# A change to a kernel

A Trainium2 kernel in Tile. Each change is traced through the code before it is run; then its result is given, and at the end why.

## The inputs

From the reference program:

~~~python
D_MODEL = 1024
BATCH = 1
SEQ = 256
DEPTH = 1
HEAD_DIM = 64
ROT_DIM = HEAD_DIM // 4
ROPE_THETA = 500000.0
QBLK = 128
DA_HEADS = 4
DA_V_DIM = 2 * HEAD_DIM
DA_QK_W = DA_HEADS * 2 * HEAD_DIM
DA_V_W = DA_HEADS * DA_V_DIM
DIL_PAIRS = ((128, 1), (512, 4), (2048, 16))
DIL_GROUPS = len(DIL_PAIRS)
DIL_HEADS = 8
DIL_W = DIL_HEADS * HEAD_DIM
IN_COLS = 2 * DA_QK_W + DA_V_W + 3 * DIL_GROUPS * DIL_W + 2 * D_MODEL
N_EXPERTS = 32
TOP_K = 4
D_FF = D_MODEL
SWIGLU_ALPHA = 1.702
SWIGLU_LIMIT = 7.0
MOE_BLK = 128
DN_ALPHA = (2 * DEPTH) ** 0.25
DN_BETA = (8 * DEPTH) ** -0.25
EPS = 1e-5
kernel_name = "hybrid_diffattn_dilated_moe_deepnorm"
_drawn_inputs = setup_inputs
def setup_inputs(seed: int = 0) -> dict:
    key = jax.random.key(seed)
    ks = jax.random.split(key, 24)
    f32 = jnp.float32
    L = DEPTH
    def nrm(k, shape, scale):
        return jax.random.normal(k, shape, f32) * scale
    return {
        "x": nrm(ks[0], (BATCH, SEQ, D_MODEL), 1.0),
        "w_in": nrm(ks[1], (L, D_MODEL, IN_COLS), D_MODEL ** -0.5),
        "b_gate": nrm(ks[2], (L, 2 * D_MODEL), 0.02),
        "lam_q1": nrm(ks[3], (L, HEAD_DIM), 0.1),
        "lam_k1": nrm(ks[4], (L, HEAD_DIM), 0.1),
        "lam_q2": nrm(ks[5], (L, HEAD_DIM), 0.1),
        "lam_k2": nrm(ks[6], (L, HEAD_DIM), 0.1),
        "subln_g": 1.0 + nrm(ks[7], (L, DA_V_DIM), 0.02),
        "w_oa": nrm(ks[8], (L, DA_V_W, D_MODEL), DA_V_W ** -0.5),
        "w_ob": nrm(ks[9], (L, DIL_W, D_MODEL), DIL_W ** -0.5),
        "w_o": nrm(ks[10], (L, D_MODEL, D_MODEL), DN_BETA * D_MODEL ** -0.5),
        "ln1_g": 1.0 + nrm(ks[11], (L, D_MODEL), 0.02),
        "ln1_b": nrm(ks[12], (L, D_MODEL), 0.02),
        "w_router": nrm(ks[13], (L, D_MODEL, N_EXPERTS), D_MODEL ** -0.5),
        "b_router": nrm(ks[14], (L, N_EXPERTS), 0.01),
        "w_gu": nrm(ks[15], (L, N_EXPERTS, D_MODEL, 2 * D_FF), D_MODEL ** -0.5),
        "b_gu": nrm(ks[16], (L, N_EXPERTS, 2 * D_FF), 0.02),
        "w_down": nrm(ks[17], (L, N_EXPERTS, D_FF, D_MODEL), DN_BETA * D_FF ** -0.5),
        "b_down": nrm(ks[18], (L, N_EXPERTS, D_MODEL), 0.02),
        "ln2_g": 1.0 + nrm(ks[19], (L, D_MODEL), 0.02),
        "ln2_b": nrm(ks[20], (L, D_MODEL), 0.02),
    }
def setup_inputs(seed=0):
    import zlib
    import numpy as np
    out = dict(_drawn_inputs(seed))
    spreads = {}
    factors = {'b_gate': 7.744,
     'lam_q1': 4.492,
     'lam_k1': 3.65,
     'lam_q2': 8.0,
     'subln_g': 5.358,
     'b_router': 4.492,
     'b_gu': 8.0,
     'b_down': 6.44,
     'ln2_g': 2.835,
     'ln2_b': 2.949}
    for name, (base, spread) in spreads.items():
        noise = np.random.default_rng([zlib.crc32(name.encode()), seed]).standard_normal(out[name].shape)
        drawn = base * np.exp(spread * noise) if base else spread * noise
        out[name] = __import__('jax').numpy.asarray(drawn.astype(out[name].dtype))
    for name, factor in factors.items():
        out[name] = (out[name] * factor).astype(out[name].dtype)
    return out
~~~

## The kernel

This version passes the check below. Parts that the changes do not touch are left out, as marked.

~~~python
from contextlib import ExitStack
import concourse.bass as bass
import concourse.tile as tile
from concourse import mybir
from concourse._compat import with_exitstack
F32 = mybir.dt.float32
F32R = mybir.dt.float32r
BF = mybir.dt.bfloat16
I32 = mybir.dt.int32
U32 = mybir.dt.uint32
AF = mybir.ActivationFunctionType
OP = mybir.AluOpType
AX = mybir.AxisListType
PSUM = bass.MemoryType.PSUM
T = 256
D = 1024
NE = 32
ALPHA = 2.0 ** 0.25
EPS = 1e-5
# ... lines 20 to 23 left out
NST = 2
C_ID, C_TRI, C_IO0, C_IO1 = 0, 128, 256, 384
# ... lines 26 to 33 stand in the diff
    nc = tc.nc
    def bcast(ap):
        return bass.AP(tensor=ap.tensor, offset=ap.offset, ap=[[0, 128]] + [list(a) for a in ap.ap])
# ... lines 37 to 43 stand in the diff
        nc.sync.dma_start(xt[:, k:k + 2], x_t[:, k:k + 2])
        nc.sync.dma_start(w0[:, k * 512:k * 512 + 1024], wmix[0, :, k * 512:k * 512 + 1024])
    cst = cp.tile([128, NCONST], F32)
    nc.sync.dma_start(cst, consts)
    ident = cst[:, C_ID:C_ID + 128]
    mhalf = cst[:, C_NH:C_NH + 1]
    x1 = xp.tile([128, 2, D], F32)
    def wchunk(i):
        if i == 0:
            return w0
        w = ringa.tile([128, 4096], F32, tag="slot", name="w")
        nc.sync.dma_start(w, wmix[i])
        return w
    tri = cp.tile([128, 128], BF)
    nc.vector.tensor_copy(tri, cst[:, C_TRI:C_TRI + 128])
    ones = cp.tile([128, 128], BF)
    nc.vector.memset(ones, 1.0)
# ... lines 61 to 76 stand in the diff
        nc.scalar.copy(h, src)
        nc.vector.tensor_tensor(l, src, h.bitcast(F32), op=OP.subtract)
    for k in range(8):
        split(xh[:, k], xl[:, k], xt[:, k])
    lsum = cp.tile([128, 4], F32)
    scr = sc.tile([128, 64], F32, tag="ya", name="scr")
    pending = []
    def product(ah, al, w, kk, n, outs):
        def go(k0, first, last):
            wv = w.rearrange("p (k n) -> p k n", k=kk)
            for k in range(kk):
                if k == kk * 3 // 4:
                    while pending:
# ... lines 90 to 92 left out
                    h = ws.tile([128, 512], F32R, tag="wh", name="wh")
                    l = ws.tile([128, 512], F32R, tag="wl", name="wl")
# ... lines 95 to 103 left out
    def proj(i):
        acc = [ps1.tile([128, 512], F32, tag="acc", name="acc", bufs=4) for _ in range(2)]
# ... lines 106 to 108 left out
    def proj_qk(i):
        acc = proj(i)
# ... lines 111 to 127 left out
                p = ps1.tile([128, 4, 128], F32, tag="tp", name="tp", bufs=2)
# ... lines 129 to 133 left out
    def proj_v(i):
        acc = proj(i)
# ... lines 136 to 144 left out
    nc.sync.dma_start(lamt.rearrange("p a d -> p (a d)"), bcast(lam))
    nc.sync.dma_start(slg, bcast(subln))
    va = proj_v(2)
    for j in range(2):
        nc.vector.tensor_tensor_reduce(scr, lamt[:, 2 * j], lamt[:, 2 * j + 1], scale=1.0, scalar=0.0,
                                       op0=OP.mult, op1=OP.add, accum_out=lsum[:, j:j + 1])
    nc.scalar.activation(lsum[:, 0:2], lsum[:, 0:2], AF.Exp)
    nc.vector.tensor_scalar(lsum[:, 2:3], lsum[:, 0:1], lsum[:, 1:2], LAMBDA_INIT, op0=OP.subtract, op1=OP.add)
# ... lines 153 to 160 stand in the diff
        for c in range(2):
            s = ps1.tile([128, 2, T], F32, tag="s", name="s", bufs=2)
            rs = slice(c * 64, c * 64 + 64)
            for t in range(2):
                nc.tensor.matmul(s[:, t], qa[rs, h, t * 128:t * 128 + 128], ka[rs, h, :], start=True, stop=True)
            for t in range(2):
                i = 2 * c + t
                nc.vector.tensor_tensor_reduce(e[:, c, t], s[:, t], msk[:, t, 0:256], scale=1.0, scalar=-3e38,
                                               op0=OP.add, op1=OP.max, accum_out=st[:, i:i + 1])
        nc.vector.tensor_scalar(st[:, 4:8], st[:, 0:4], -0.125, None, op0=OP.mult)
# ... lines 171 to 178 left out
        p = ps1.tile([128, 2, 2, 128], F32, tag="tp", name="tp", bufs=2)
# ... lines 180 to 194 left out
        nc.vector.tensor_scalar(sq[:, 2:4], sq[:, 0:2], 1.0 / 128, EPS, op0=OP.mult, op1=OP.add)
        nc.gpsimd.tensor_tensor(sq[:, 4:6], sq[:, 2:4], mhalf.to_broadcast([128, 2]), op=OP.pow)
        p2 = ps1.tile([128, 2, 128], F32, tag="tp", name="tp", bufs=2)
        for t in range(2):
            nc.vector.scalar_tensor_tensor(ya[:, t], o[:, t], sq[:, 4 + t:5 + t], slg, op0=OP.mult, op1=OP.mult)
            nc.tensor.transpose(p2[:, t], ya[:, t], ident)
        split(yah[:, h], yal[:, h], p2.rearrange("p a b -> p (a b)"))
    qg, kg, vg = [], [], []
    for g in range(3):
# ... lines 204 to 211 stand in the diff
            ts = slice(t * 128, t * 128 + 128)
            ss = [ps1.tile([128, 512], F32, tag="s", name="s", bufs=2) for _ in range(2)]
            for g, cs, ks in ((0, slice(0, 256), slice(0, 256)), (1, slice(256, 384), ts), (2, slice(384, 512), ts)):
                for j in range(2):
                    rs = slice(j * 64, j * 64 + 64)
                    nc.tensor.matmul(ss[j][:, cs], qg[g][rs, c, ts], kg[g][rs, c, ks], start=True, stop=True)
            eT = []
            for j in range(2):
                e = sc.tile([128, 512], F32, tag="e", name="ed", bufs=2)
                st = sc.tile([128, 4], F32, tag="std", name="std", bufs=3)
                nc.vector.tensor_tensor_reduce(e, ss[j], msk[:, t, 256:768], scale=1.0, scalar=-3e38,
                                               op0=OP.add, op1=OP.max, accum_out=st[:, 0:1])
                nc.vector.tensor_scalar(st[:, 1:2], st[:, 0:1], -0.125, None, op0=OP.mult)
                nc.scalar.activation(e, e, AF.Exp, bias=st[:, 1:2], scale=0.125, accum_out=st[:, 2:3])
                nc.vector.reciprocal(st[:, 3:4], st[:, 2:3])
                nc.vector.tensor_scalar(e, e, st[:, 3:4], None, op0=OP.mult)
                p = ps1.tile([128, 4, 128], F32, tag="tp", name="tp", bufs=2)
                for k in range(4):
                    nc.tensor.transpose(p[:, k], e[:, k * 128:k * 128 + 128], ident)
                eT.append(sc.tile([128, 4, 128], F32, tag="pT", name="eT"))
                nc.scalar.copy(eT[j], p)
            for k in range(4):
                v = (vg[0][:, 0], vg[0][:, 1], vg[1][:, t], vg[2][:, t])[k]
                for j in range(2):
# ... lines 236 to 258 stand in the diff
        for k in ks:
            for c in cs:
                h, l = alloc(k, c)
                split(h, l, wv[:, k, c * 512:c * 512 + 512])
                out[k, c] = (h, l)
        return out
    def three(o, ah, al, hl, k, t, first, last):
        ts = slice(t * 128, t * 128 + 128)
        nc.tensor.matmul(o, ah[:, k, ts], hl[0], start=first, stop=False)
        nc.tensor.matmul(o, ah[:, k, ts], hl[1], start=False, stop=False)
        nc.tensor.matmul(o, al[:, k, ts], hl[0], start=False, stop=last)
    def fresh(k, c):
        h = ws.tile([128, 512], F32R, tag="wh", name="wh")
        l = ws.tile([128, 512], F32R, tag="wl", name="wl")
        return h, l
    def accs():
        return [[ps1.tile([128, 512], F32, tag="acc", name="acc", bufs=4) for _ in range(2)] for _ in range(2)]
# ... lines 276 to 283 stand in the diff
            for k in range(4):
                hl = pieces(w, [k], [c], fresh)[k, c]
                for t in range(2):
                    three(acc[t][c], yh, yl, hl, k, t, k == 0, k == 3)
            for t in range(2):
                g = gates[:, t, 2 * b + c]
                nc.vector.scalar_tensor_tensor(g, g, 1.0, acc[t][c], op0=OP.add, op1=OP.mult)
                if b == 1:
                    nc.vector.tensor_tensor(g, g, gates[:, t, c], op=OP.add)
                    p = ps1.tile([128, 4, 128], F32, tag="tp", name="tp", bufs=2)
                    for k in range(4):
                        nc.tensor.transpose(p[:, k], g[:, k * 128:k * 128 + 128], ident)
                    h = mh[:, 4 * c:4 * c + 4, t * 128:t * 128 + 128]
# ... lines 297 to 446 stand in the diff
        e = bass.ds(nc.sync.value_load(idx, min_val=0, max_val=NE - 1), 1)
        return [w[e].rearrange("o p f -> (o p) f") for w in EW]
    def fetch(w, s, n, parts=1):
        for i in range(parts):
            sl = slice(i * n // parts, (i + 1) * n // parts)
            nc.sync.dma_start(w[:, sl], s[:, sl])
    filled = [0]
    def fill():
        i = filled[0]
        filled[0] += 1
        if i >= len(ITEMS):
            return
        if ITEMS[i] == "norm":
            norm_table(i)
            return
        j, c = ITEMS[i]
        if c == 0:
            src[j] = sources(j, order[0:1, j:j + 1] if j >= NST else None)
        n = 4112 if c == 0 else 4096
# ... lines 466 to 490 stand in the diff
                nc.tensor.transpose(p[:, t], og[:, t], ident)
            nc.scalar.copy(ogT, p)
# ... lines 493 to 499 stand in the diff
                for t in range(2):
                    nc.tensor.matmul(p[:, i, 0:n], x1[:, t, (k + i) * 128:(k + i) * 128 + 128], oh[:, t, 0:n],
                                     start=t == 0, stop=t == 1)
# ... lines 503 to 509 stand in the diff
        return bias
    def expert_in(ws_, xg, b, n, act, done):
        g = psg.tile([128, 512], F32, tag="gu", name="gu")
# ... lines 513 to 519 stand in the diff
            if done and k % 4 == 3:
                done()
# ... lines 522 to 537 stand in the diff
            nc.vector.scalar_tensor_tensor(act[:, 4 * n:4 * n + 4], h[:, :, 1], 1.0, sg, op0=OP.add, op1=OP.mult)
        later(2, flip)
    def expert_out(ws_, act, ogT, done):
        d = psg.tile([128, 512], F32, tag="gu", name="dn")
# ... lines 542 to 545 left out
                                 start=k == 0, stop=k == 7)
        for k in range(8):
# ... lines 548 to 554 stand in the diff
                                  for n in range(2)])
    y = psy.tile([128, 2, 2, 512], F32)
    touched = set()
    def add_to_y(lhs, rhs, t, n):
        nc.tensor.matmul(y[:, t, n], lhs, rhs, start=(t, n) not in touched, stop=False, skip_group_check=True)
        touched.add((t, n))
    def cols(a, k, j):
        return [a[:, k + t, j:j + 1] for t in range(2)]
    def io(b):
        return cst[:, C_IO0 + 128 * b:C_IO0 + 128 * b + 128]
    key = cp.tile([128, NE], F32)
    col = cp.tile([NE, 4], F32)
# ... lines 567 to 592 left out
    def sort_b():
# ... lines 594 to 598 left out
    def gates_of_four():
# ... lines 600 to 603 left out
        for t in range(2):
            nc.vector.tensor_scalar(gw[:, t], gw[:, t], gs[:, 4 + t:5 + t], None, op0=OP.mult)
            nc.vector.tensor_tensor(eq[:, t], eq[:, t], gw[:, t][:, :, None].to_broadcast([128, 4, NE]), op=OP.mult)
            nc.vector.tensor_reduce(rg[:, 2 + t], eq[:, t].rearrange("p j e -> p e j"), axis=AX.X, op=OP.add)
    def sort_c():
        p = psm.tile([NE, 4, 128], F32, tag="m", name="prt")
        for j in range(4):
            nc.tensor.transpose(p[:, j], rg[:, j], ident)
        nc.vector.tensor_copy(rgT, p)
    def sort_d():
        p = psm.tile([128, 4, NE], F32, tag="m", name="prs")
        for j in range(4):
# ... lines 616 to 626 stand in the diff
        for m in range(1, 4):
            nc.gpsimd.tensor_scalar(ov[:, 2], ov[:, 0], 64.0 * m, None, op0=OP.is_gt)
            nc.gpsimd.tensor_tensor(ov[:, 1], ov[:, 1], ov[:, 2], op=OP.add)
        nc.gpsimd.memset(cums, 0.0)
        nc.gpsimd.tensor_copy(cums[:, 0, 1:], ov[:, 1])
        for m in range(5):
            s = 1 << m
            a, b = cums[:, m % 2], cums[:, (m + 1) % 2]
            nc.gpsimd.tensor_copy(b[:, 1:1 + s], a[:, 1:1 + s])
# ... lines 636 to 679 stand in the diff
                later(2, lambda t=t, n=n: (add_to_y(rgT[:, 2 + t], bdn[:, n * 512:n * 512 + 512], t, n),
# ... lines 681 to 697 stand in the diff
                residual()
            if n == 1 and j + 1 < NE:
                prepare(j + 1)
        for b in range(nb):
            w6 = [chunks.get((j, c)) for c in range(6)]
            expert_out(w6, acts[b], ogTs[b], fill if b == nb - 1 else None)
    drain()
    lnt = chunks["norm"]
# ... lines 706 to 714 stand in the diff
            nc.vector.tensor_scalar(sel[:, 1], cum[:, 0:NE], cnt, -64.0, op0=OP.subtract, op1=OP.mult)
            nc.vector.tensor_tensor(sel[:, 1], sel[:, 1], cap, op=OP.add)
            for i, row in enumerate([oc[:, 0], sel[:, 1], rgs[:, 0], rgs[:, 1], rgs[:, 2], rgs[:, 3]]):
                nc.vector.tensor_tensor_reduce(sel[:, 2], sel[:, 0], row, scale=1.0, scalar=0.0, op0=OP.mult,
                                               op1=OP.add, accum_out=val[:, i:i + 1])
            nc.vector.tensor_copy(ei, val[:, 0:1])
            for t in range(2):
                nc.vector.tensor_scalar(val[:, 2 + t:3 + t], val[:, 2 + t:3 + t], val[:, 1:2], None, op0=OP.subtract)
            sr = sources(NE, ei[0:1, 0:1])
# ... lines 724 to 739 stand in the diff
            expert_out(w6, act, ogT, None)
            drain()
            nc.vector.tensor_scalar(cnt, cnt, 1.0, None, op0=OP.add)
    for t in range(2):
        stt = cp.tile([128, 2, 6], F32, tag="bns", name="bns", bufs=2)
        mv = cp.tile([128, 4], F32, tag="mv", name="mv", bufs=2)
        for c in range(2):
            nc.vector.bn_stats(stt[:, c], y[:, t, c])
        norm_end(stt, mv)
        hs = [x1[:, t, c * 512:c * 512 + 512] for c in range(2)]
        gb = [(lnt[:, c * 512:c * 512 + 512], lnt[:, D + c * 512:D + c * 512 + 512]) for c in range(2)]
# ... lines 751 to 768 left out
def _layout(inputs):
# ... lines 770 to 789 left out
    bias = inputs["b_gu"][0].reshape(NE, 2, 8, 128).transpose(0, 3, 2, 1).reshape(NE, 128, 16)
# ... lines 791 to 793 left out
    dn = inputs["w_down"][0].reshape(NE, 2, 4, 128, D).transpose(1, 0, 3, 2, 4).reshape(2, NE, 128, 4096)
# ... lines 795 to 802 left out
    c[:, C_IOE:C_IOE + NE] = p[:NE]
# ... lines 804 to 806 left out
    for t in range(2):
        c[:, C_CC + 16 * t:C_CC + 16 * t + 16] = np.concatenate([cos[t], cos[t]], axis=1)
        c[:, C_SS + 16 * t:C_SS + 16 * t + 16] = np.concatenate([-sin[t], sin[t]], axis=1)
    e = np.arange(NE)
    key = (31 - e) + np.where(e < NST, 65536.0 * (NST - e), 0.0)
    c[:, C_KEY:C_KEY + NE] = key
    c[:NE, C_KEYC] = key
# ... lines 814 to 819 stand in the diff
    m = np.full((2, 128, 768), NEG, np.float32)
    q = order.reshape(2, 128, 1)
    k = order.reshape(1, 1, T)
    m[:, :, 0:256][k <= q] = 0.0
    m[:, :, 256:512][(k <= q) & (q - k <= 128)] = 0.0
    ks = order.reshape(2, 1, 128)
    m[:, :, 512:640][(ks <= q) & ((q - ks) % 4 == 0)] = 0.0
    m[:, :, 640:768][(ks <= q) & ((q - ks) % 16 == 0)] = 0.0
    a["masks"] = m.transpose(1, 0, 2)
    return a, order
_ARGS = ["x_tok", "x_t", "wmix", "b_gate", "lam", "subln", "ln", "lnc", "w_r", "b_r", "wg0", "wg1", "wg2", "wg3", "wd0",
         "wd1", "b_down", "consts", "masks"]
def kernel(**inputs):
# ... lines 833 to 838 left out
    for name in _ARGS:
        a = np.ascontiguousarray(laid[name])
        arrays[f"in_{name}_dram"] = a
        args.append(nc.dram_tensor(f"in_{name}_dram", a.shape, mybir.dt.from_np(a.dtype), kind="ExternalInput").ap())
    args.append(nc.dram_tensor("out_0_dram", (2, 128, D), F32, kind="ExternalOutput").ap())
# ... lines 844 to 850 left out
~~~

## The check

Each version is built for the chip and then run in the instruction-level simulator with its race detector on. The run must end, and the outputs must be finite and agree with the reference within bounds. A version can fail by a data race, a semaphore race, a deadlock, NaN or inf, wrong values, a read of memory that it has not written, or a refusal by the build. The simulator fills memory that was never written with NaN and refuses most reads of bytes that still belong to an earlier tile. Tile gives a tile its slot at its first write; tiles of one tag take their slots in the order in which the code first writes them, while other ready work may be reordered; a deadlock over slots is found when the kernel is built.

## Change 1, to the kernel above

~~~diff
--- before.py
+++ after.py
@@ -26,8 +26,8 @@
 C_CC, C_SS = 512, 544
 C_KEY, C_POS, C_CAP = 576, 608, 640
 C_KEYC, C_ECOL = 672, 673
-C_NH, C_IOE, C_FOLD = 674, 675, 707
-NCONST = 739
+C_NH, C_IOE, C_FOLD, C_ONE = 674, 675, 707, 739
+NCONST = 740
 @with_exitstack
 def layer(ctx: ExitStack, tc: tile.TileContext, x_tok, x_t, wmix, b_gate, lam, subln, ln, lnc, w_r, b_r,
           wg0, wg1, wg2, wg3, wd0, wd1, b_down, consts, masks, out):
@@ -37,7 +37,7 @@
     cp = ctx.enter_context(tc.tile_pool(name="cp", bufs=1, side="left"))
     ringa = ctx.enter_context(tc.tile_pool(name="ringa", bufs=3, side="left"))
     xp = ctx.enter_context(tc.tile_pool(name="xp", bufs=1, side="right"))
-    wk0 = ctx.enter_context(tc.tile_pool(name="wk0", bufs=1, side="right"))
+    gp = ctx.enter_context(tc.tile_pool(name="gp", bufs=1, side="right"))
     xt = ringa.tile([128, 8, T], F32, tag="slot", name="xt")
     w0 = ringa.tile([128, 4096], F32, tag="slot", name="w")
     for k in range(0, 8, 2):
@@ -61,16 +61,17 @@
     mix = ExitStack()
     att = ExitStack()
     mp = mix.enter_context(tc.tile_pool(name="mp", bufs=1, side="right"))
-    ws = mix.enter_context(tc.tile_pool(name="ws", bufs=3, side="right"))
+    ws = mix.enter_context(tc.tile_pool(name="ws", bufs=4, side="right"))
     ap = att.enter_context(tc.tile_pool(name="ap", bufs=1, side="left"))
     sc = att.enter_context(tc.tile_pool(name="sc", bufs=2, side="left"))
     ps1s = ExitStack()
     ps1 = ps1s.enter_context(tc.tile_pool(name="ps1", bufs=1, space=PSUM))
     msk = ap.tile([128, 2, 768], F32)
-    bc = mp.tile([128, 2, D], F32, tag="bc", name="bgate")
-    wr = mp.tile([128, 8, NE], F32, tag="wr", name="wr")
+    wr = mp.tile([128, 8, NE], F32, name="wr")
     brow = mp.tile([128, NE], F32, name="brow")
+    csr = mp.tile([128, NE], F32, name="csr")
     wrg = mp.tile([128, 8, NE], F32, name="wrg")
+    bc = mp.tile([128, D], F32, tag="bc", name="bgate")
     xh = mp.tile([128, 8, T], F32R, tag="ah", name="xh")
     xl = mp.tile([128, 8, T], F32R, tag="al", name="xl")
     def split(h, l, src):
@@ -153,8 +154,11 @@
     neglam = lsum[:, 3:4]
     nc.vector.tensor_scalar(neglam, lsum[:, 2:3], -1.0, None, op0=OP.mult)
     nc.vector.tensor_scalar(slg, slg, 1.0 - LAMBDA_INIT, None, op0=OP.mult)
-    yah = mp.tile([128, 4, T], F32R, tag="yah", name="yah")
-    yal = mp.tile([128, 4, T], F32R, tag="yal", name="yal")
+    g0 = gp.tile([128, 4112], F32, tag="g0", name="g0")
+    g1 = gp.tile([128, 4112], F32, tag="g1", name="g1")
+    gates = g0[:, 0:4096].rearrange("p (t g n) -> p t g n", t=2, g=4)
+    yah, yal, ybh, ybl = [g1[:, i * 1024:i * 1024 + 1024].bitcast(F32R).rearrange("p (k n) -> p k n", k=4)
+                          for i in range(4)]
     for h in range(4):
         e = sc.tile([128, 2, 2, T], F32, tag="e", name="e", bufs=2)
         st = sc.tile([128, 16], F32, tag="st", name="st")
@@ -204,8 +208,6 @@
         qg.append(proj_qk(3 + 3 * g))
         kg.append(proj_qk(4 + 3 * g))
         vg.append(proj_v(5 + 3 * g))
-    ybh = mp.tile([128, 4, T], F32R, tag="ybh", name="ybh")
-    ybl = mp.tile([128, 4, T], F32R, tag="ybl", name="ybl")
     for c in range(4):
         o = ps1.tile([128, 2, 128], F32, tag="acc", name="o", bufs=4)
         for t in range(2):
@@ -236,23 +238,23 @@
                     nc.tensor.matmul(o[j * 64:j * 64 + 64, t], v[:, c * 128 + j * 64:c * 128 + j * 64 + 64], eT[j][:, k],
                                      start=k == 0, stop=k == 3)
         split(ybh[:, c], ybl[:, c], o.rearrange("p a b -> p (a b)"))
-    gates = mp.tile([128, 2, 4, 512], F32, tag="gates", name="gates")
-    nc.sync.dma_start(bc.rearrange("p a d -> p (a d)"), bcast(b_gate))
+    nc.sync.dma_start(bc, bcast(b_gate[0:D]))
     nc.sync.dma_start(x1, x_tok)
     nc.sync.dma_start(wr, w_r)
     lncol = cp.tile([128, 2, 8], F32, name="lncol")
     nc.sync.dma_start(lncol, lnc)
     nc.sync.dma_start(brow, bcast(b_r))
     nc.gpsimd.tensor_tensor(wrg, wr, lncol[:, 0][:, :, None].to_broadcast([128, 8, NE]), op=OP.mult)
-    def proj_gate(g):
+    def proj_gate(g, bc):
         acc = proj(12 + g)
         for t in range(2):
-            nc.vector.tensor_tensor(gates[:, t, g], acc[t], bc[:, g // 2, (g % 2) * 512:(g % 2) * 512 + 512],
+            nc.vector.tensor_tensor(gates[:, t, g], acc[t], bc[:, (g % 2) * 512:(g % 2) * 512 + 512],
                                     op=OP.add)
             nc.scalar.activation(gates[:, t, g], gates[:, t, g], AF.Tanh, scale=0.5)
     att.close()
     ringb = ExitStack()
     ringbp = ringb.enter_context(tc.tile_pool(name="ringb", bufs=4, side="left", reuse_waits="tile"))
+    wk0 = ringb.enter_context(tc.tile_pool(name="wk0", bufs=1, side="left", reuse_waits="tile"))
     def pieces(w, ks, cs, alloc):
         wv = w.rearrange("p (k n) -> p k n", k=4)
         out = {}
@@ -276,8 +278,11 @@
     mh = mp.tile([128, 8, T], F32R, tag="ah", name="mh")
     ml = mp.tile([128, 8, T], F32R, tag="al", name="ml")
     for b, (yh, yl) in enumerate(((yah, yal), (ybh, ybl))):
-        proj_gate(2 * b)
-        proj_gate(2 * b + 1)
+        if b:
+            bc = mp.tile([128, D], F32, tag="bc", name="bgate")
+            nc.sync.dma_start(bc, bcast(b_gate[D:]))
+        proj_gate(2 * b, bc)
+        proj_gate(2 * b + 1, bc)
         acc = accs()
         w = wchunk(16 + b)
         for c in range(2):
@@ -297,150 +302,23 @@
                     nc.scalar.activation(h, p, AF.Copy, scale=0.5)
                     nc.vector.scalar_tensor_tensor(ml[:, 4 * c:4 * c + 4, t * 128:t * 128 + 128], p, 0.5,
                                                    h.bitcast(F32), op0=OP.mult, op1=OP.subtract)
-    lnt = mp.tile([128, 2, D], F32, tag="bc", name="ln1t")
-    nc.sync.dma_start(lnt.rearrange("p a d -> p (a d)"), bcast(ln[0].rearrange("a d -> (a d)")))
-    p = ps1.tile([128, NE], F32, tag="s", name="bw", bufs=2)
+    p = ps1.tile([128, 2, NE], F32, tag="s", name="bw", bufs=2)
     for k in range(8):
-        nc.tensor.matmul(p, lncol[:, 1, k:k + 1].to_broadcast([128, 128]), wr[:, k], start=k == 0, stop=k == 7)
-    nc.vector.tensor_tensor(brow, brow, p, op=OP.add)
-    acc = accs()
-    w = wchunk(18)
-    for k in range(4):
-        for c in range(2):
-            hl = pieces(w, [k], [c], fresh)[k, c]
-            for t in range(2):
-                three(acc[t][c], mh, ml, hl, k, t, k == 0, False)
-    w = wchunk(19)
-    w3h = mp.tile([128, 4, 2, 512], F32R, tag="gates", name="w3h")
-    w3l = [mp.tile([128, 2, 512], F32R, tag=n, name="w3l") for n in ("yah", "yal", "ybh", "ybl")]
-    hls = pieces(w, range(4), range(2), lambda k, c: (w3h[:, k, c], w3l[k][:, c]))
-    for t in range(2):
-        for c in range(2):
-            for k in range(4):
-                three(acc[t][c], mh, ml, hls[k, c], 4 + k, t, False, k == 3)
-    lg = cp.tile([128, 2, NE], F32)
-    top = cp.tile([128, 2, 8], F32)
-    tix = cp.tile([128, 2, 8], U32)
-    tixf = cp.tile([128, 2, 4], F32)
-    eq = mp.tile([128, 2, 4, NE], F32, tag="wr", name="eq")
-    mkb = cp.tile([128, 2, NE], BF)
-    io32 = cst[:, C_IOE:C_IOE + NE]
-    pr = ps1.tile([128, 2, NE], F32, tag="s", name="pr", bufs=2)
-    rg = cp.tile([128, 4, NE], F32)
-    oh0 = wk0.tile([128, 2, 64 * NST], F32, name="oh0")
-    xg0 = wk0.tile([128, 8, 64 * NST], F32, name="xg0")
-    def normed(t, c):
-        if c == 0:
-            mvs[t] = (cp.tile([128, 2, 6], F32, tag="bns", name="bns", bufs=2),
-                      cp.tile([128, 4], F32, tag="mv", name="mv", bufs=2))
-        zs = x1[:, t, c * 512:c * 512 + 512]
-        nc.vector.scalar_tensor_tensor(zs, zs, ALPHA, acc[t][c], op0=OP.mult, op1=OP.add)
-        nc.vector.bn_stats(mvs[t][0][:, c], zs)
-    def norm_end(stt, mv):
-        nc.vector.bn_aggr(mv[:, 0:2], stt)
-        nc.vector.tensor_scalar(mv[:, 2:3], mv[:, 1:2], EPS, None, op0=OP.add)
-        nc.gpsimd.tensor_tensor(mv[:, 3:4], mv[:, 2:3], mhalf, op=OP.pow)
-    def norm_rows(t):
-        norm_end(*mvs[t])
-        for c in range(2):
-            z = x1[:, t, c * 512:c * 512 + 512]
-            nc.vector.tensor_scalar(z, z, mvs[t][1][:, 0:1], mvs[t][1][:, 3:4], op0=OP.subtract, op1=OP.mult)
-    def flip_rows(t):
-        out = []
-        for c in range(2):
-            p = ps1.tile([128, 4, 128], F32, tag="tp", name="tp", bufs=2)
-            for k in range(4):
-                nc.tensor.transpose(p[:, k], x1[:, t, (4 * c + k) * 128:(4 * c + k) * 128 + 128], ident)
-            zT = ws.tile([128, 4, 128], F32, tag="wl" if t else "wh", name="zT")
-            nc.scalar.copy(zT, p)
-            out.append(zT)
-        return out
-    def logits(t, zT):
-        lt = ps1.tile([128, 128], F32, tag="s", name="lt", bufs=2)
-        for c in range(2):
-            for k in range(4):
-                nc.tensor.matmul(lt[32 * k:32 * k + 32, :], wrg[:, 4 * c + k], zT[c][:, k], start=c == 0, stop=c == 1)
-        lts = ws.tile([128, 128], F32, tag="lts", name="lts", bufs=1)
-        nc.scalar.copy(lts, lt)
-        lp = ps1.tile([128, NE], F32, tag="tp", name="lp", bufs=2)
-        nc.tensor.matmul(lp, lts, cst[:, C_FOLD:C_FOLD + NE], start=True, stop=True)
-        return lp
-    def top4(t, lp):
-        nc.vector.tensor_tensor(lg[:, t], lp, brow, op=OP.add)
-        nc.vector.max(top[:, t], lg[:, t])
-        nc.vector.max_index(tix[:, t], top[:, t], lg[:, t])
-        nc.vector.tensor_copy(tixf[:, t], tix[:, t, 0:4])
-        nc.vector.tensor_tensor(eq[:, t], io32[:, None, :].to_broadcast([128, 4, NE]),
-                                tixf[:, t][:, :, None].to_broadcast([128, 4, NE]), op=OP.is_equal)
-        with nc.allow_low_precision("zeros and ones"):
-            nc.vector.tensor_reduce(mkb[:, t], eq[:, t].rearrange("p j e -> p e j"), axis=AX.X, op=OP.add)
-    def ranks(t):
-        if t:
-            nc.tensor.matmul(pr[:, 1], ones, mkb[:, 0], start=True, stop=False)
-        nc.tensor.matmul(pr[:, t], tri, mkb[:, t], start=not t, stop=True)
-        nc.vector.scalar_tensor_tensor(rg[:, t], pr[:, t], 1.0, mkb[:, t], op0=OP.add, op1=OP.mult)
-        for j in range(NST):
-            nc.vector.tensor_scalar(oh0[:, t, j * 64:j * 64 + 64], cst[:, C_IO0:C_IO0 + 64], rg[:, t, j:j + 1], None,
-                                    op0=OP.is_equal)
-    def first_rows(t):
-        for k in range(8):
-            nc.tensor.matmul(xg0p[k // 4][:, k % 4], x1[:, t, k * 128:k * 128 + 128], oh0[:, t],
-                             start=t == 0 and k % 4 == 0, stop=t == 1, skip_group_check=True)
-    def first_out():
-        for k in range(8):
-            g, b = lncol[:, 0, k:k + 1], lncol[:, 1, k:k + 1]
-            if k % 2:
-                nc.scalar.activation(xg0[:, k], xg0p[k // 4][:, k % 4], AF.Identity, bias=b, scale=g)
-            else:
-                nc.vector.tensor_scalar(xg0[:, k], xg0p[k // 4][:, k % 4], g, b, op0=OP.mult, op1=OP.add)
-    mvs = {}
-    man = ExitStack()
-    man.enter_context(tc.manual_schedule())
-    if True:
-        normed(0, 0)
-        normed(0, 1)
-        norm_rows(0)
-        normed(1, 0)
-        normed(1, 1)
-        norm_rows(1)
-        zT = flip_rows(0)
-        lp = logits(0, zT)
-        top4(0, lp)
-        zT = flip_rows(1)
-        lp = logits(1, zT)
-        xg0p = [ps1.tile([128, 4, 128], F32, tag="acc", name="xgp0", bufs=4) for _ in range(2)]
-        ranks(0)
-        first_rows(0)
-        top4(1, lp)
-        ranks(1)
-        first_rows(1)
-        first_out()
-    ps1s.close()
-    pb = ExitStack()
-    psm = pb.enter_context(tc.tile_pool(name="psm", bufs=2, space=PSUM, reuse_waits="tile"))
-    psg = pb.enter_context(tc.tile_pool(name="psg", bufs=2, space=PSUM, reuse_waits="tile"))
-    psy = pb.enter_context(tc.tile_pool(name="psy", bufs=1, space=PSUM, reuse_waits="tile"))
-    waiting = []
-    def step(f):
-        f()
-        for d in waiting:
-            d[0] -= 1
-        while waiting and waiting[0][0] <= 0:
-            waiting.pop(0)[1]()
-    def later(delay, f):
-        waiting.append([delay, f])
-    def drain():
-        while waiting:
-            waiting.pop(0)[1]()
+        nc.tensor.matmul(p[:, 0], lncol[:, 1, k:k + 1].to_broadcast([128, 128]), wr[:, k], start=k == 0, stop=k == 7)
+    for k in range(8):
+        nc.tensor.matmul(p[:, 1], cst[:, C_ONE:C_ONE + 1].to_broadcast([128, 128]), wrg[:, k], start=k == 0,
+                         stop=k == 7)
+    nc.vector.tensor_tensor(brow, brow, p[:, 0], op=OP.add)
+    nc.vector.tensor_copy(csr, p[:, 1])
     EW = [wg0, wg1, wg2, wg3, wd0, wd1]
-    SLOTS = [ringbp] * 4 + [ringa] * 3 + ["c"] * 2
+    B, A, C0, C1, DD = (ringbp, "slot"), (ringa, "slot"), (gp, "g0"), (gp, "g1"), (None, "slot")
+    SLOTS = [B, B, B, B, A, C0, C1, A, A, DD]
     ITEMS = [(j, c) for j in range(NE) for c in range(6)]
     ITEMS.insert(6 * (NE - 1), "norm")
     chunks, src = {}, {}
     def slot(i, n):
-        pool = SLOTS[i % len(SLOTS)]
-        w = (ringcp if pool == "c" else pool).tile([128, n], F32, tag="slot", name="w")
-        return w
+        pool, tag = SLOTS[i % len(SLOTS)]
+        return (pool or ringd).tile([128, n], F32, tag=tag, name="w")
     def sources(j, idx):
         if j < NST:
             return [e[j] for e in EW]
@@ -466,25 +344,175 @@
         w = slot(i, n)
         fetch(w, src[j][c], n, 4 if j == NE - 1 and c > 3 else 1)
         chunks[j, c] = w
+    acc = accs()
+    w = wchunk(18)
+    w19 = wchunk(19)
+    for _ in range(len(SLOTS) - 1):
+        fill()
+    for k in range(4):
+        for c in range(2):
+            hl = pieces(w, [k], [c], fresh)[k, c]
+            for t in range(2):
+                three(acc[t][c], mh, ml, hl, k, t, k == 0, False)
+    for k in range(4):
+        hl = pieces(w19, [k], [0], fresh)[k, 0]
+        for t in range(2):
+            three(acc[t][0], mh, ml, hl, 4 + k, t, False, k == 3)
+    lg = mp.tile([128, 2, NE], F32, name="lg")
+    lgs = mp.tile([128, 2, NE], F32, name="lgs")
+    top = cp.tile([128, 2, 8], F32)
+    tix = cp.tile([128, 2, 8], U32)
+    tixf = cp.tile([128, 2, 4], F32)
+    mkb = cp.tile([128, 2, NE], BF)
+    io32 = cst[:, C_IOE:C_IOE + NE]
+    rg = cp.tile([128, 4, NE], F32)
+    eq = mp.tile([128, 2, 4, NE], F32, name="eq")
+    zT0 = mp.tile([128, 2, 4, 128], F32, tag="bc", name="zT0")
+    oh0 = wk0.tile([128, 2, 64 * NST], F32, name="oh0")
+    xg0 = [wk0.tile([128, 2, 64 * NST], F32, name=f"xg0{k}") for k in range(4)]
+    mvs = [(cp.tile([128, 2, 6], F32, tag="bns", name="bns", bufs=2),
+            cp.tile([128, 5], F32, tag="mv", name="mv", bufs=2)) for _ in range(2)]
+    def normed(t, c):
+        zs = x1[:, t, c * 512:c * 512 + 512]
+        nc.vector.scalar_tensor_tensor(zs, zs, ALPHA, acc[t][c], op0=OP.mult, op1=OP.add)
+        nc.vector.bn_stats(mvs[t][0][:, c], zs)
+    def norm_end(stt, mv):
+        nc.vector.bn_aggr(mv[:, 0:2], stt)
+        nc.vector.tensor_scalar(mv[:, 2:3], mv[:, 1:2], EPS, None, op0=OP.add)
+        nc.gpsimd.tensor_tensor(mv[:, 3:4], mv[:, 2:3], mhalf, op=OP.pow)
+    def norm_shift(t, mv):
+        nc.vector.scalar_tensor_tensor(mv[:, 4:5], mv[:, 0:1], -1.0, mv[:, 3:4], op0=OP.mult, op1=OP.mult)
+        nc.vector.scalar_tensor_tensor(lgs[:, t], csr, mv[:, 4:5], brow, op0=OP.mult, op1=OP.add)
+    def norm_rows(t):
+        mv = mvs[t][1]
+        for c in range(2):
+            z = x1[:, t, c * 512:c * 512 + 512]
+            nc.scalar.activation(z, z, AF.Identity, bias=mv[:, 4:5], scale=mv[:, 3:4])
+    def flip_rows(t, c):
+        p = ps1.tile([128, 4, 128], F32, tag="tp", name="tp", bufs=2)
+        for k in range(4):
+            nc.tensor.transpose(p[:, k], x1[:, t, (4 * c + k) * 128:(4 * c + k) * 128 + 128], ident)
+        zT = ws.tile([128, 4, 128], F32, tag="wh", name="zT") if c else zT0[:, t]
+        nc.scalar.copy(zT, p)
+        return zT
+    def logits(lt, zT, c):
+        for k in range(4):
+            nc.tensor.matmul(lt[32 * k:32 * k + 32, :], wrg[:, 4 * c + k], zT[:, k], start=c == 0, stop=c == 1)
+    def logits_end(lt):
+        lts = ws.tile([128, 128], F32, tag="lts", name="lts", bufs=2)
+        nc.scalar.copy(lts, lt)
+        lp = ps1.tile([128, NE], F32, tag="tp", name="lp", bufs=2)
+        nc.tensor.matmul(lp, lts, cst[:, C_FOLD:C_FOLD + NE], start=True, stop=True)
+        return lp
+    def top4(t, lp):
+        nc.vector.scalar_tensor_tensor(lg[:, t], lp, mvs[t][1][:, 3:4], lgs[:, t], op0=OP.mult, op1=OP.add)
+        nc.vector.max(top[:, t], lg[:, t])
+        nc.vector.max_index(tix[:, t], top[:, t], lg[:, t])
+        nc.vector.tensor_copy(tixf[:, t], tix[:, t, 0:4])
+        nc.vector.tensor_tensor(eq[:, t], io32[:, None, :].to_broadcast([128, 4, NE]),
+                                tixf[:, t][:, :, None].to_broadcast([128, 4, NE]), op=OP.is_equal)
+        with nc.allow_low_precision("zeros and ones"):
+            nc.vector.tensor_reduce(mkb[:, t], eq[:, t].rearrange("p j e -> p e j"), axis=AX.X, op=OP.add)
+    def ranks(t):
+        if t:
+            nc.tensor.matmul(pr[:, 1], ones, mkb[:, 0], start=True, stop=False)
+        nc.tensor.matmul(pr[:, t], tri, mkb[:, t], start=not t, stop=True)
+        nc.vector.scalar_tensor_tensor(rg[:, t], pr[:, t], 1.0, mkb[:, t], op0=OP.add, op1=OP.mult)
+        for j in range(NST):
+            nc.vector.tensor_scalar(oh0[:, t, j * 64:j * 64 + 64], cst[:, C_IO0:C_IO0 + 64], rg[:, t, j:j + 1], None,
+                                    op0=OP.is_equal)
+    def first_rows(t, ks):
+        for k in ks:
+            nc.tensor.matmul(xg0p[k // 2][:, k % 2], x1[:, t, k * 128:k * 128 + 128], oh0[:, t],
+                             start=t == 0 and k % 2 == 0, stop=t == 1, skip_group_check=True)
+    def first_out(i):
+        for u in range(2):
+            k = 2 * i + u
+            g, b = lncol[:, 0, k:k + 1], lncol[:, 1, k:k + 1]
+            if i % 2:
+                nc.scalar.activation(xg0[i][:, u], xg0p[i][:, u], AF.Identity, bias=b, scale=g)
+            else:
+                nc.vector.tensor_scalar(xg0[i][:, u], xg0p[i][:, u], g, b, op0=OP.mult, op1=OP.add)
+    man = ExitStack()
+    man.enter_context(tc.manual_schedule())
+    hls = pieces(w19, range(4), [1], fresh)
+    lt = [ps1.tile([128, 128], F32, tag="s", name="lt", bufs=2) for _ in range(2)]
+    normed(0, 0)
+    normed(1, 0)
+    for k in range(4):
+        three(acc[0][1], mh, ml, hls[k, 1], 4 + k, 0, False, k == 3)
+    logits(lt[0], flip_rows(0, 0), 0)
+    zTb = flip_rows(1, 0)
+    normed(0, 1)
+    norm_end(*mvs[0])
+    norm_shift(0, mvs[0][1])
+    for k in range(2):
+        three(acc[1][1], mh, ml, hls[k, 1], 4 + k, 1, False, k == 3)
+    logits(lt[1], zTb, 0)
+    zTa = flip_rows(0, 1)
+    for k in range(2, 4):
+        three(acc[1][1], mh, ml, hls[k, 1], 4 + k, 1, False, k == 3)
+    logits(lt[0], zTa, 1)
+    normed(1, 1)
+    norm_end(*mvs[1])
+    lp0 = logits_end(lt[0])
+    logits(lt[1], flip_rows(1, 1), 1)
+    norm_rows(0)
+    top4(0, lp0)
+    norm_shift(1, mvs[1][1])
+    lp1 = logits_end(lt[1])
+    norm_rows(1)
+    pr = ps1.tile([128, 2, NE], F32, tag="s", name="pr", bufs=2)
+    xg0p = [ps1.tile([128, 2, 128], F32, tag="acc", name="xgp0", bufs=4) for _ in range(4)]
+    ranks(0)
+    top4(1, lp1)
+    first_rows(0, range(4))
+    ranks(1)
+    first_rows(0, range(4, 8))
+    for i in range(4):
+        first_rows(1, [2 * i, 2 * i + 1])
+        first_out(i)
+    ps1s.close()
+    pb = ExitStack()
+    psy = pb.enter_context(tc.tile_pool(name="psy", bufs=1, space=PSUM, reuse_waits="tile"))
+    psm = pb.enter_context(tc.tile_pool(name="psm", bufs=2, space=PSUM, reuse_waits="tile"))
+    psg = pb.enter_context(tc.tile_pool(name="psg", bufs=2, space=PSUM, reuse_waits="tile"))
+    mix.close()
+    ex = ExitStack()
+    ringd = ex.enter_context(tc.tile_pool(name="ringd", bufs=1, side="right", reuse_waits="tile"))
+    wk = ex.enter_context(tc.tile_pool(name="wk", bufs=1, side="right", reuse_waits="tile"))
+    waiting = []
+    def step(f):
+        f()
+        for d in waiting:
+            d[0] -= 1
+        while waiting and waiting[0][0] <= 0:
+            waiting.pop(0)[1]()
+    def later(delay, f):
+        waiting.append([delay, f])
+    def drain():
+        while waiting:
+            waiting.pop(0)[1]()
     def norm_table(i):
-        w = slot(i, 2 * D)
+        w = slot(i, 2 * D + 512)
         chunks["norm"] = w
-        lrow = wk.tile([4, 512], F32, tag="gt", name="lrow", bufs=2)
-        nc.scalar.dma_start(lrow, ln[1])
-        def part(i):
-            p = psm.tile([128, 512], F32, tag="m", name="lnp")
-            nc.tensor.matmul(p, ident[0:4, i:i + 1].to_broadcast([4, 128]), lrow, start=True, stop=True)
-            nc.scalar.copy(w[:, i * 512:i * 512 + 512], p)
+        nc.sync.dma_start(w[0:4, 2 * D:], ln[1])
+    def spread(lrow, i):
+        p = psm.tile([128, 512], F32, tag="m", name="lnp")
+        nc.tensor.matmul(p, ident[0:4, i:i + 1].to_broadcast([4, 128]), lrow, start=True, stop=True)
+        return p
+    def norm_spread():
+        w = chunks["norm"]
         for i in range(4):
-            later(2, lambda i=i: part(i))
+            later(3, lambda i=i: nc.scalar.copy(w[:, i * 512:i * 512 + 512], spread(w[0:4, 2 * D:], i)))
     def onehot(rank, io, oh):
         for t in range(2):
             nc.vector.tensor_scalar(oh[:, t], io[:, 0:64], rank[t], None, op0=OP.is_equal)
     def weighted(rank, gate, io):
-        og = wk.tile([128, 2, 128], F32, tag="og", name="og", bufs=2)
+        og = wk.tile([128, 2, 128], F32, tag="og", name="og")
         for t in range(2):
             nc.vector.tensor_scalar(og[:, t], io, rank[t], gate[t], op0=OP.is_equal, op1=OP.mult)
-        ogT = wk.tile([128, 2, 128], F32, tag="ogT", name="ogT", bufs=3)
+        ogT = wk.tile([128, 2, 128], F32, tag="ogT", name="ogT", bufs=2)
         def flip():
             p = psm.tile([128, 2, 128], F32, tag="m", name="ogp")
             for t in range(2):
@@ -493,7 +521,7 @@
         later(2, flip)
         return ogT
     def gather(oh, n):
-        xg = wk.tile([128, 8, 128], F32, tag="xg", name="xg", bufs=3)
+        xg = wk.tile([128, 8, 128], F32, tag="xg", name="xg", bufs=2)
         def half(k):
             p = psm.tile([128, 4, 128], F32, tag="m", name="xgp")
             for i in range(4):
@@ -503,7 +531,7 @@
             nc.vector.tensor_copy(xg[:, k:k + 4, 0:n], p[:, :, 0:n])
         later(1, lambda: half(0))
         later(1, lambda: half(4))
-        return xg
+        return lambda k: xg[:, k]
     def bias_of(ws_):
         bias = cp.tile([128, 16], F32, tag="bgu", name="bgu", bufs=3)
         nc.gpsimd.tensor_copy(bias, ws_[0][:, 4096:4112])
@@ -513,7 +541,7 @@
         def pair(k):
             w = ws_[2 * n + k // 4][:, (k % 4) * 1024:(k % 4) * 1024 + 1024]
             for u in range(2):
-                nc.tensor.matmul(g[u * 64:u * 64 + 64, :], xg[:, k, b * 64:b * 64 + 64], w[:, u * 512:u * 512 + 512],
+                nc.tensor.matmul(g[u * 64:u * 64 + 64, :], xg(k)[:, b * 64:b * 64 + 64], w[:, u * 512:u * 512 + 512],
                                  start=k == 0, stop=k == 7)
         for k in range(8):
             step(lambda: pair(k))
@@ -522,16 +550,16 @@
         return g
     def expert_in_end(bias, g, n, act):
         bias = bias[:, 8 * n:8 * n + 8].rearrange("p (c u) -> p c u", u=2)
-        gt = wk.tile([128, 512], F32, tag="gt", name="gt", bufs=2)
+        gt = wk.tile([128, 512], F32, tag="gt", name="gt", bufs=3)
         nc.scalar.copy(gt, g)
         def flip():
             p = psm.tile([128, 4, 2, 64], F32, tag="m", name="gup")
             for c in range(4):
                 nc.tensor.transpose(p[:, c].rearrange("p u s -> p (u s)"), gt[:, c * 128:c * 128 + 128], ident)
-            h = wk.tile([128, 4, 2, 64], F32, tag="h", name="h", bufs=2)
+            h = wk.tile([128, 4, 2, 64], F32, tag="h", name="h")
             nc.vector.tensor_tensor(h, p, bias[:, :, :, None].to_broadcast([128, 4, 2, 64]), op=OP.add)
             nc.vector.tensor_scalar(h[:, :, 0], h[:, :, 0], 7.0, None, op0=OP.min)
-            sg = wk.tile([128, 4, 64], F32, tag="sg", name="sg", bufs=2)
+            sg = wk.tile([128, 4, 64], F32, tag="sg", name="sg")
             nc.scalar.activation(sg, h[:, :, 0], AF.Sigmoid, scale=1.702)
             nc.vector.tensor_scalar(h[:, :, 1], h[:, :, 1], 7.0, -7.0, op0=OP.min, op1=OP.max)
             nc.vector.tensor_tensor(sg, sg, h[:, :, 0], op=OP.mult)
@@ -548,7 +576,7 @@
             step(lambda: pair(k))
             if done and k % 4 == 3:
                 done()
-        dn = wk.tile([128, 512], F32, tag="dn", name="ds_", bufs=2)
+        dn = wk.tile([128, 512], F32, tag="gt", name="ds_", bufs=3)
         nc.scalar.copy(dn, d)
         for t in range(2):
             later(2, lambda t=t: [add_to_y(ogT[n * 64:n * 64 + 64, t], dn[n * 64:n * 64 + 64, :], t, n)
@@ -616,11 +644,16 @@
             nc.tensor.matmul(p[:, j], rgT[:, j], perm, start=True, stop=True)
         nc.vector.tensor_copy(rgs, p)
     def scale_rows():
-        for t in range(2):
-            for c in range(2):
-                h = slice(c * 512, c * 512 + 512)
-                nc.vector.tensor_tensor(x1[:, t, h], x1[:, t, h], lnt[:, 0, h], op=OP.mult)
-                nc.vector.tensor_tensor(x1[:, t, h], x1[:, t, h], lnt[:, 1, h], op=OP.add)
+        lrow = wk.tile([4, 512], F32, tag="gt", name="lrow", bufs=3)
+        nc.sync.dma_start(lrow, ln[0])
+        def part(c, i):
+            p = spread(lrow, 2 * i + c)
+            for t in range(2):
+                z = x1[:, t, c * 512:c * 512 + 512]
+                nc.vector.tensor_tensor(z, z, p, op=(OP.mult, OP.add)[i])
+        for c in range(2):
+            for i in range(2):
+                later(3, lambda c=c, i=i: part(c, i))
     def overflow():
         nc.gpsimd.tensor_tensor(ov[:, 0], oc[:, 1], cap, op=OP.subtract)
         nc.gpsimd.tensor_scalar(ov[:, 1], ov[:, 0], 0.0, None, op0=OP.is_gt)
@@ -636,44 +669,31 @@
             nc.gpsimd.tensor_tensor(b[:, 1 + s:], a[:, 1 + s:], a[:, 1:1 + NE - s], op=OP.add)
         nc.gpsimd.tensor_copy(nov, cum[:, NE:NE + 1])
         nc.gpsimd.memset(cnt, 0.0)
-    for _ in range(7):
-        fill()
+    bdn = wk.tile([NE, D], F32, tag="xg", name="bdn", bufs=2)
+    nc.sync.dma_start(bdn, b_down)
     gates_of_four()
     later(1, sort_a)
-    later(2, sort_b)
-    later(2, sort_c)
-    later(2, sort_d)
-    w6 = [chunks[0, c] for c in range(6)]
-    bias0 = bias_of(w6)
-    psum0 = expert_in(w6, xg0, 0, 0, None, None)
-    assert not waiting
+    later(4, sort_b)
+    later(1, sort_c)
+    later(3, sort_d)
     scale_rows()
-    overflow()
-    mix.close()
-    ex = ExitStack()
-    ringcp = ex.enter_context(tc.tile_pool(name="ringc", bufs=2, side="right", reuse_waits="tile"))
-    wk = ex.enter_context(tc.tile_pool(name="wk", bufs=2, side="right", reuse_waits="tile"))
-    fill()
-    fill()
-    fill()
+    later(1, overflow)
     fill()
     blocks = [(j, b) for j, (_, nb) in enumerate(SCHED) for b in range(nb)]
-    place = {(j, 0): (xg0, j) for j in range(NST)}
+    place = {(j, 0): (lambda k: xg0[k // 2][:, k % 2], j) for j in range(NST)}
     def prepare(j):
         for b in range(SCHED[j][1]):
             if (j, b) not in place:
                 i = blocks.index((j, b))
                 two = blocks[i:i + 2]
-                oh = wk.tile([128, 2, 128], F32, tag="oh", name="oh", bufs=2)
+                oh = wk.tile([128, 2, 128], F32, tag="oh", name="oh")
                 for i, (jj, bb) in enumerate(two):
                     onehot(cols(rgs, 0, jj), io(bb), oh[:, :, i * 64:i * 64 + 64])
                 xg = gather(oh, 64 * len(two))
                 for i, jb in enumerate(two):
                     place[jb] = (xg, i)
     def residual():
-        bdn = wk.tile([NE, D], F32, tag="xg", name="bdn", bufs=3)
-        nc.scalar.dma_start(bdn, b_down)
-        aid = wk.tile([128, 128], F32, tag="og", name="aid", bufs=2)
+        aid = wk.tile([128, 128], F32, tag="oh", name="aid")
         nc.vector.tensor_scalar(aid, ident, ALPHA, None, op0=OP.mult)
         for t in range(2):
             for n in range(2):
@@ -681,17 +701,16 @@
                                            add_to_y(aid, x1[:, t, n * 512:n * 512 + 512], t, n)))
     for j, (_, nb) in enumerate(SCHED):
         w6 = [chunks.get((j, c)) for c in range(6)]
-        acts = [wk.tile([128, 8, 64], F32, tag="act", name="act", bufs=3) for _ in range(nb)]
+        acts = [wk.tile([128, 8, 64], F32, tag="act", name="act", bufs=2) for _ in range(nb)]
         ogTs = []
-        bias = bias_of(w6) if j else bias0
+        bias = bias_of(w6)
+        if j == NE - 1:
+            norm_spread()
         for n in range(2):
             for b in range(nb):
                 xg, i = place[j, b]
                 w6 = [chunks.get((j, c)) for c in range(6)]
-                if (j, n) == (0, 0):
-                    expert_in_end(bias, psum0, n, acts[b])
-                else:
-                    expert_in_end(bias, expert_in(w6, xg, i, n, acts[b], fill if b == nb - 1 else None), n, acts[b])
+                expert_in_end(bias, expert_in(w6, xg, i, n, acts[b], fill if b == nb - 1 else None), n, acts[b])
                 if n == 0:
                     ogTs.append(weighted(cols(rgs, 0, j), cols(rgs, 2, j), io(b)))
             if n == 0 and j == 1:
@@ -706,9 +725,9 @@
     n_over = nc.values_load(nov[0:1, 0:1], min_val=0, max_val=48)
     with tc.If(n_over > 0):
         with tc.For_i(0, n_over, 1):
-            sel = wk.tile([128, 3, NE], F32, tag="sel", name="sel", bufs=1)
-            val = wk.tile([128, 8], F32, tag="val", name="val", bufs=1)
-            ei = wk.tile([128, 1], I32, tag="ei", name="ei", bufs=1)
+            sel = wk.tile([128, 3, NE], F32, tag="og", name="sel")
+            val = cp.tile([128, 8], F32, tag="val", name="val")
+            ei = cp.tile([128, 1], I32, tag="ei", name="ei")
             nc.vector.tensor_scalar(sel[:, 0], cum[:, 1:], cnt, None, op0=OP.is_gt)
             nc.vector.tensor_scalar(sel[:, 1], cum[:, 0:NE], cnt, None, op0=OP.is_le)
             nc.vector.tensor_tensor(sel[:, 0], sel[:, 0], sel[:, 1], op=OP.mult)
@@ -724,16 +743,16 @@
             w6 = []
             for c in range(6):
                 n = 4112 if c == 0 else 4096
-                w = slot(len(SLOTS) - 2 + c, n)
+                w = slot((0, 1, 2, 3, 4, 7)[c], n)
                 fetch(w, sr[c], n)
                 w6.append(w)
-            oh = wk.tile([128, 2, 128], F32, tag="oh", name="oh", bufs=2)
+            oh = wk.tile([128, 2, 128], F32, tag="oh", name="oh")
             rank = [val[:, 2 + t:3 + t] for t in range(2)]
             onehot(rank, io(0), oh[:, :, 0:64])
             ogT = weighted(rank, [val[:, 4 + t:5 + t] for t in range(2)], io(0))
             xg = gather(oh, 64)
             drain()
-            act = wk.tile([128, 8, 64], F32, tag="act", name="act", bufs=3)
+            act = wk.tile([128, 8, 64], F32, tag="act", name="act", bufs=2)
             bias = bias_of(w6)
             for n in range(2):
                 expert_in_end(bias, expert_in(w6, xg, 0, n, act, None), n, act)
@@ -814,6 +833,7 @@
     c[:NE, C_ECOL] = e
     c[:, C_POS:C_POS + NE] = [r for r, _ in SCHED]
     c[:, C_NH] = -0.5
+    c[:, C_ONE] = 1.0
     c[:, C_FOLD:C_FOLD + NE] = p[:, None] % NE == p[None, :NE]
     c[:, C_CAP:C_CAP + NE] = [64 * n for _, n in SCHED]
     a["consts"] = c
~~~

### Trace

1. The hunks, in order.
- Constants: `C_ONE`=739, `NCONST`=740.
- `gp` replaces `wk0` on the right; `wk0` moves to the left behind `ringb`. `ws` gets 4 buffers. `bc` is halved and `csr` is added.
- `yah..ybl` become F32R views of `g1`; `gates` becomes a view of `g0`. `bc` is loaded twice.
- The router works on unnormalised rows. `p` is `[128,2,NE]`, and `lg`, `lgs`, `eq`, `zT0` are in `mp`.
- `SLOTS` has ten entries, with nine fills before the w18/w19 products. The manual region is reordered. `mix.close()` and pools `ringd`, `wk` come earlier.
- `norm_spread`, `spread`, a new `scale_rows` and new delays are added. `wk` buffer counts shrink, with shared tags `gt`, `oh`, `og`, `xg`.
- The overflow loop takes slots 0,1,2,3,4,7; `val` and `ei` move to `cp`. `c[:, C_ONE]=1.0`.

2. Constants. The consts array is filled at column 739, and `C_FOLD+32`=739 does not overlap it. `csr` multiplies ones by `wrg`, so it holds the column sums of `wrg`. Closed.

3. Views. `g1[:, i*1024:...]` for i=0..3 covers 0..4095 of 4112. `split` writes each view before the `three` matmuls read it. `gates` is 2·4·512=4096 columns. Item 5 reuses `g0` and item 6 reuses `g1`; every read of `gates` and `y*` stands above those fills. Closed.

4. `bc`. One slot serves bgate 0, bgate 1 and `zT0` (2·4·128·4=4096 bytes). They are first written in code order, and `proj_gate(2 * b, bc)` passes the current one. Closed.

5. Logits. Normalised logits equal r·(z·wrg) − m·r·csr + brow. `mv[:,4:5]` is −m·r, `lgs` adds csr·mv4+brow, and `top4` forms lp·r+lgs. The values agree. `flip_rows` reads raw `x1` before `norm_rows` overwrites it in place, for both t and both halves. `norm_rows` precedes `first_rows`. Each Vector instruction has one PSUM tensor. Closed.

6. PSUM bits. In `lt`, the four k write quadrants 0,32,64,96. Start at c=0 touches each quadrant once and c=1 adds, which fits the Trainium skill's PSUM page: clearing is per bank and quadrant. In `xg0p`, start at even k clears the bank; odd k finds its bits clear and overwrites; t=1 adds. In `p`, the second group's start clears bits after the first group's eight matmuls, and data stays. Closed.

7. Slots in the manual region. Can `wh` starve? `hls` takes 4. `flip_rows(0,1)` takes the slot of `hls[0,1]`, last read by `acc[1][1]` k=0, already issued. `flip_rows(1,1)` takes k=1's. `tp` goes A,B,A,B(lp0),A,B(lp1); `lp1` waits for `top4(0)`, issued earlier on Vector, whose inputs are all ahead. `pr` takes `lt[0]`'s bank after its copy. The four `xg0p` take the acc banks after `normed`. Closed.

8. Nine fills. Items 4,7,8 use `ringa`. Item 4 takes the slot before w18, item 7 takes w18's, item 8 takes w19's. w19's last readers are `pieces(w19, range(4), [1], fresh)`, inside `manual_schedule` and below the fill. Is there a cycle? Those readers run on Scalar and Vector and need w19's DMA, issued before. Item 8's DMA is on sync, and no sync instruction behind it feeds them. There is no runtime cycle. Whether the scheduler lets a pending outside DMA wait on a manual reader is not shown. The item stays a risk.

9. Steady ring. Ten items are filled before expert 0: nine, then `fill()` for item 9 in `ringd`. The first `done()` comes after k=3 and item 10 takes slot 0, chunk (0,0), just finished. Item 14 follows item 4, item 15 item 5. Six fills per expert replace six chunks. Item 12 (expert 2) reads `order` at step 12; `sort_b` runs at step 4. "norm" is item 186, 186 mod 10 = 6, `g1`, 2560 columns. The overflow loop never touches `g1`, so `lnt` survives. Closed.

10. Waiting list. Every entry is decremented at each step. `sort_a` runs at step 1. At step 4 `sort_b` reaches 0, and c, d, the four parts and overflow follow. `rgs` is ready before `weighted` after step 8. `lrow` is released at step 4, before the first `gt`. `spread(lrow, 2*i+c)` gives scale then shift, in order. Closed.

11. Shrunk tags. Only `C_IO0` and `C_IO1` serve `io(b)`, so nb ≤ 2. `act` with 2 holds both blocks. `ogT` of the last expert is released within two steps, before the next `weighted`. `oh`: one `prepare` needs at most one gather, as `two` covers both blocks; `aid` is consumed in the eight steps before `prepare(2)`. `og`: b=0's flip runs within b=1's `expert_in`. `xg`: bdn is read during expert 1, before a third tile. `sel` in `og` is last read before `weighted`. Closed.

12. Lifetime across `mix.close()`. `eq` is an `mp` tile, and `gates_of_four()` reads and rewrites it after the close. Can new data land there first? In `mp` it starts at 1024+128+128+1024+4096+16384+512=23296 and ends at 24320. `ringd` covers 0..16448 of that region. If `wk` lays out tags by first use, `xg` covers 16448..24640; `bdn` in its first slot ends at 20544 and misses `eq`. The second `xg` slot is written by Vector in a later gather, behind the sorting chain that read `eq`. Item 9's DMA is traced after `gates_of_four()`, so with `reuse_waits="tile"` it waits for the users of `eq` wherever it shares their bytes. The bytes hold `eq` when read. Whether the builder objects to an access after a pool closes is not shown.

13. Space, expert phase.
- Left: 49344+65792+5120=120256.
- Right: 8192+32896+16448+25600=83136.
- Together 203392, leaving 9600 or a little less of about 208 KiB for `cp`.
- Mix phase: right 8192+32896+24320+17408=82816, so 203072.

The old expert phase was 201728, so growth is 1664 bytes. Several `cp` tiles are in left-out lines, so the total cannot be formed; the visible ones stay below 9600.

14. Weighing. Arithmetic, PSUM bits, ring and queue order all close. What remains depends on the builder: item 8's slot across the manual boundary, `eq` after the close, and space. None follows to a certain failure from the printed lines. The riskiest access is `eq` in `gates_of_four`, closed as data in step 12. The forecast is a narrow pass.

Verdict before the run: it passes the check (chance of passing: 57 in 100).

### Result

The version passed the check.

## Why change 1 passed

A near version deadlocked:

~~~text
DeadlockException: Deadlock detected!
Tile zT_2726 (needed by I-2727, InstTensorCopy from kernel.py::395) is waiting for a slot of tag 'wh' of pool 'ws' (bufs=4); all of that tag's slots are held by wh_2687, wh_2691, wh_2695, wh_2699.
If the tiles on a line above must be live at the same time, raise bufs= for their tag or give some of them another tag.
  line 863, in kernel: with tile.TileContext(nc) as tc:
~~~

From that version to this one:

~~~diff
--- before.py
+++ after.py
@@ -367,5 +367,6 @@
     io32 = cst[:, C_IOE:C_IOE + NE]
     rg = cp.tile([128, 4, NE], F32)
-    eq = mp.tile([128, 2, 4, NE], F32, tag="bc", name="eq")
+    eq = mp.tile([128, 2, 4, NE], F32, name="eq")
+    zT0 = mp.tile([128, 2, 4, 128], F32, tag="bc", name="zT0")
     oh0 = wk0.tile([128, 2, 64 * NST], F32, name="oh0")
     xg0 = [wk0.tile([128, 2, 64 * NST], F32, name=f"xg0{k}") for k in range(4)]
@@ -392,5 +393,5 @@
         for k in range(4):
             nc.tensor.transpose(p[:, k], x1[:, t, (4 * c + k) * 128:(4 * c + k) * 128 + 128], ident)
-        zT = ws.tile([128, 4, 128], F32, tag="wh", name="zT")
+        zT = ws.tile([128, 4, 128], F32, tag="wh", name="zT") if c else zT0[:, t]
         nc.scalar.copy(zT, p)
         return zT
@@ -442,5 +443,5 @@
         three(acc[0][1], mh, ml, hls[k, 1], 4 + k, 0, False, k == 3)
     logits(lt[0], flip_rows(0, 0), 0)
-    zT1 = flip_rows(1, 0)
+    zTb = flip_rows(1, 0)
     normed(0, 1)
     norm_end(*mvs[0])
@@ -448,9 +449,9 @@
     for k in range(2):
         three(acc[1][1], mh, ml, hls[k, 1], 4 + k, 1, False, k == 3)
-    logits(lt[1], zT1, 0)
-    zT0 = flip_rows(0, 1)
+    logits(lt[1], zTb, 0)
+    zTa = flip_rows(0, 1)
     for k in range(2, 4):
         three(acc[1][1], mh, ml, hls[k, 1], 4 + k, 1, False, k == 3)
-    logits(lt[0], zT0, 1)
+    logits(lt[0], zTa, 1)
     normed(1, 1)
     norm_end(*mvs[1])
@@ -677,5 +678,5 @@
     later(3, sort_d)
     scale_rows()
-    overflow()
+    later(1, overflow)
     fill()
     blocks = [(j, b) for j, (_, nb) in enumerate(SCHED) for b in range(nb)]
~~~

The tightest place is tag `wh` of pool `ws`, with four slots. `hls = pieces(w19, range(4), [1], fresh)` fills all four. After the `acc[0][1]` products, each piece is still owed a read by the `acc[1][1]` products.

In the near version every `flip_rows` call took a `wh` tile. The first call, `flip_rows(0, 0)`, stands before any `acc[1][1]` product in the manual order. Its tile waited for a slot that only later instructions could release. The message says this: `zT_2726` waits for tag `wh`, held by four `wh` tiles. That the call is `flip_rows(0, 0)` is likely, since the message does not name it.

Here `if c else zT0[:, t]` sends both early flips to `zT0`. It lies in the `bc` slot, whose last `bgate` readers are in `proj_gate`, before the manual region. `flip_rows(0, 1)` still needs `wh`, but it follows `for k in range(2)` on `acc[1][1]`, which ends the reads of two pieces. `flip_rows(1, 1)` uses the second freed slot. The rule comes from the message: a tile waits until a slot of its tag is free. Fixed order in the manual region follows from the code and this failure.

On a chip. No chip run of this version is shown, and a pass in the simulator leaves that open.

The trace in hindsight. The forecast was right. Against the deadlock shown, steps 4 and 7 decided it: `zT0` in `bc`, then `wh` slots freed by `acc[1][1]` at k=0 and k=1. Step 14 nevertheless names `eq` as the riskiest access.

Step 12 is false in "`ringd` covers 0..16448": ring positions ending in 9 are odd and never hold c=0, and 189 holds (31, 2), so the tile is 16384 bytes. On the step's layout, `bdn` ends at 20480 and still misses `eq`.

Step 13 is false in "83136", "203392", "leaving 9600" and "growth is 1664": the values are 83072, 203328, about 9,500 and 1600.

The pass settles the doubts about item 8's slot, `eq` after `mix.close()`, and space. The bound on `cp` rested on left-out lines.

To carry over. When a new tile shares a tag with pieces that stay live inside a manually ordered region, count the tag's holders at its first write and find which reads free a slot without waiting for that write, directly or behind another instruction in the manual order.
